# A change to a kernel

A Trainium2 kernel in Tile. Each change is traced through the code before it is run; then its result is given, and at the end why.

## The inputs

From the reference program:

~~~python
D_MODEL = 1024
BATCH = 1
SEQ = 256
DEPTH = 2
HEAD_DIM = 64
Q_BLOCK = 128
GLA_HEADS = 4
GLA_DK = 64
GLA_DV = 128
GLA_GATE_RANK = 16
GLA_GATE_TAU = 16.0
GLA_CHUNK = 64
DSA_HEADS = 8
IDX_HEADS = 8
IDX_DIM = 64
DSA_TOPK_MAX = 256
FOX_HEADS = 8
FORGET_BIAS_MEAN = 2.0
DIL_HEADS = 8
DIL_PATTERNS = ((128, 1), (512, 4), (2048, 16))
REL_BUCKETS = 32
REL_MAX_DIST = 2048
REL_HEADS = 8
D_FF = 2816
N_EXPERTS = 8
TOP_K = 2
D_FF_EXPERT = 3584
ALPHA = (2 * DEPTH) ** 0.25
BETA = (8 * DEPTH) ** -0.25
LN_EPS = 1e-5
AB_SPLITS = (GLA_HEADS * GLA_DK, GLA_HEADS * GLA_DK, GLA_HEADS * GLA_DV, GLA_HEADS * GLA_DV, GLA_GATE_RANK,
             DSA_HEADS * HEAD_DIM, DSA_HEADS * HEAD_DIM, DSA_HEADS * HEAD_DIM,
             IDX_HEADS * IDX_DIM, IDX_DIM, IDX_HEADS)
CD_SPLITS = (FOX_HEADS * HEAD_DIM, FOX_HEADS * HEAD_DIM, FOX_HEADS * HEAD_DIM, FOX_HEADS,
             DIL_HEADS * HEAD_DIM, DIL_HEADS * HEAD_DIM, DIL_HEADS * HEAD_DIM)
W_AB = sum(AB_SPLITS)
def setup_inputs(seed=0):
    out = dict(first_inputs(seed))
    for name, value in second_inputs(seed + 1).items():
        if name != "x":
            out[name + "_2"] = value
    return out
def setup_inputs(seed=0):
    import zlib
    import numpy as np
    out = dict(_drawn_inputs(seed))
    spreads = {}
    factors = {'b_gate_a': 4.054,
     'g_norm_a': 8.0,
     'b_forget': 33.664,
     'mix_norm_g_2': 5.167,
     'conv_b_2': 9.813,
     'conv_ln_g_2': 18.81,
     'conv_ln_b_2': 19.562,
     'ffn_norm_g_2': 3.972,
     'final_norm_g_2': 7.738}
    for name, (base, spread) in spreads.items():
        noise = np.random.default_rng([zlib.crc32(name.encode()), seed]).standard_normal(out[name].shape)
        drawn = base * np.exp(spread * noise) if base else spread * noise
        out[name] = jnp.asarray(drawn.astype(out[name].dtype))
    for name, factor in factors.items():
        out[name] = (out[name] * factor).astype(out[name].dtype)
    return out
~~~

## The kernel

This version passes the check below. Parts that the changes do not touch are left out, as marked.

~~~python
import math
from contextlib import ExitStack
import numpy as np
import concourse.bass as bass
import concourse.tile as tile
from concourse import mybir
from concourse._compat import with_exitstack
F32 = mybir.dt.float32
F32R = mybir.dt.float32r
BF16 = mybir.dt.bfloat16
I32 = mybir.dt.int32
U32 = mybir.dt.uint32
AF = mybir.ActivationFunctionType
ALU = mybir.AluOpType
AX = mybir.AxisListType
P = 128
D = 1024
T = 256
NEG = -1e30
ALPHA = 4.0 ** 0.25
FF = 2816
FFE = 3584
NE = 8
R_RAW = 3
N_SPLIT = 3
AHEAD = 2
NATIVE2 = ()
class Stream:
    def __init__(self, tc, raw_pool, pool, blocks, n_raw=R_RAW, n_split=N_SPLIT, ahead=AHEAD, native=()):
        self.tc, self.nc = tc, tc.nc
        self.raw_slots = [(raw_pool, "wraw")] * n_raw
        self.split_slots = [pool] * n_split
        self.blocks, self.native = blocks, native
        self.base_ahead = ahead
        self.ready, self.raws = [], []
        self.n_raw = self.n_used = 0
        self.more_raw = self.more_split = ([], 0)
        self.first = False
    def more(self, blocks, *pools):
        self.more_raw = ([(p, t) for p, t, n in pools for _ in range(n)], self.n_used + blocks)
    def wider(self, blocks, pool, n):
        self.more_split = ([pool] * n, self.n_used + blocks)
    @staticmethod
    def _slot(base, more, i):
        slots = base + more[0] if i < more[1] else base
        return slots[i % len(slots)]
    def _load(self):
        pool, tag = self._slot(self.raw_slots, self.more_raw, self.n_raw)
        raw = pool.tile([P, 2048], F32, tag=tag, name="wraw")
        for c in self._parts(self.n_raw):
            self.nc.sync.dma_start(raw[:, c], self.blocks[self.n_raw][:, c])
        self.n_raw += 1
        self.raws.append(raw)
    def _parts(self, i):
        return [slice(0, 2048)] if i else [slice(0, 1024), slice(1024, 2048)]
    def _split(self):
        nc = self.nc
        i = self.n_used + len(self.ready)
        raw = self.raws.pop(0)
        if i in self.native:
            self.ready.append((raw, None))
            return
        pool = self._slot(self.split_slots, self.more_split, i)
        wh = pool.tile([P, 2048], F32R, tag="wh", name="wh")
        wl = pool.tile([P, 2048], F32R, tag="wl", name="wl")
        for c in self._parts(i):
            nc.scalar.activation(wh[:, c], raw[:, c], AF.Copy)
            nc.vector.tensor_tensor(wl[:, c], raw[:, c], wh[:, c].bitcast(F32), op=ALU.subtract)
        self.ready.append((wh, wl))
    def take(self):
        if self.first:
            with self.tc.high_priority():
                self._fill()
        else:
            self._fill()
        self.n_used += 1
        return self.ready.pop(0)
    def _fill(self):
        n = len(self.blocks)
        deep = len(self.raw_slots)
        if self.n_used < self.more_raw[1]:
            deep = max(deep, min(deep + len(self.more_raw[0]), self.more_raw[1] - self.n_used))
        while self.n_raw < min(self.n_used + deep, n):
            self._load()
        ahead = self.base_ahead
        if self.n_used < self.more_split[1]:
            ahead += len(self.more_split[0])
        while self.n_used + len(self.ready) < min(self.n_used + 1 + ahead, self.n_raw):
            self._split()
@with_exitstack
def tile_model(ctx, tc, io, out, upto=None):
    nc = tc.nc
    cp = ctx.enter_context(tc.tile_pool(name="cp", bufs=1))
    xp = ctx.enter_context(tc.tile_pool(name="xp", bufs=6))
    rawp = ctx.enter_context(tc.tile_pool(name="rawp", bufs=R_RAW))
    wp = ctx.enter_context(tc.tile_pool(name="wp", bufs=N_SPLIT))
    sp = ctx.enter_context(tc.tile_pool(name="sp", bufs=4))
    ps = ctx.enter_context(tc.tile_pool(name="ps", bufs=1, space=bass.MemoryType.PSUM))
    def ffn_order(w1, w3, w2, n, lag=1):
        r = []
        for j in range(n):
            r += [w1[j], w3[j]]
            if j >= lag:
                r.append(w2[j - lag])
        return r + [w2[j] for j in range(n - lag, n)]
    NF, NM = FF // 256, FFE // 256
# ... lines 107 to 111 left out
    order += moe_order
    second = len(order)
    order += [io["w_in2"][i] for i in range(10)] + [io["w_out2"][i] for i in range(4)]
    order += ffn_order(io["w1_2"], io["w3_2"], io["w2_2"], NF)
    ws = Stream(tc, rawp, wp, order, native=[second + i for i in NATIVE2])
    groups = {"acc": (0, 1, 2, 3), "mm": (4, 5, 6, 7), "lg4": (0, 1, 2, 3), "lg": (2, 3), "ppt": (4, 5), "po": (6,),
              "pj": (7,), "acc0": (0, 1), "acc1": (2, 3)}
    turns = {g: 0 for g in groups}
    def bank(group, name):
        i = groups[group][turns[group] % len(groups[group])]
        turns[group] += 1
        return ps.tile([P, 512], F32, tag="bank%d" % i, name=name)
    def mmt(name="mm"):
        return bank("mm", name)
    def mm(o, l, r, start, stop):
        nc.tensor.matmul(o, l, r, start=start, stop=stop, skip_group_check=True)
    def mm3(o, lh, ll, rh, rl, start, stop):
        mm(o, lh, rh, start, False)
        mm(o, lh, rl, False, False)
        mm(o, ll, rh, False, stop)
    def split_to(oh, ol, src):
        nc.scalar.activation(oh, src, AF.Copy)
        nc.vector.tensor_tensor(ol, src, oh.bitcast(F32), op=ALU.subtract)
    def tok(tt):
        return slice(tt * P, (tt + 1) * P)
    def half(nh):
        return slice(nh * 512, (nh + 1) * 512)
    def load_const(pool, name):
        ap = io[name]
        t = pool.tile(list(ap.shape), F32, tag=name, name=name, bufs=1)
        nc.gpsimd.dma_start(t, ap)
        return t
    def bcast(pool, ap, name):
        t = pool.tile([P, D], F32, tag=name, name=name, bufs=1)
        nc.gpsimd.dma_start(t, ap.partition_broadcast(P))
        return t
    def ln_params(pool, gi):
        return bcast(pool, io["ln_g"][gi], "lng"), bcast(pool, io["ln_b"][gi], "lnb")
    def transpose_tile(src, tt, oh, ol, full=None, group="mm"):
        for kk in range(2):
            pt = bank(group, "ptr")
            for j in range(4):
                k = kk * 4 + j
                nc.tensor.transpose(pt[:, tok(j)], src[:, tok(k)], ident)
            v = pt.rearrange("p (j t) -> p j t", j=4)
            ks = slice(kk * 4, kk * 4 + 4)
            split_to(oh[:, ks, tok(tt)], ol[:, ks, tok(tt)], v)
            if full is not None:
                nc.scalar.activation(full[:, ks, tok(tt)], v, AF.Copy)
    def new_xT():
        h = xp.tile([P, 8, T], F32R, tag="b8", name="xTh")
        l = xp.tile([P, 8, T], F32R, tag="b8", name="xTl")
        return h, l
    def new_oT():
        h = xp.tile([P, 8, T], F32R, tag="b8", name="oTh")
        l = xp.tile([P, 8, T], F32R, tag="b8", name="oTl")
        return h, l
    def take8():
        return [w if w is None else w.rearrange("p (k n) -> p k n", k=8) for w in ws.take()]
    def take2():
        return [w.rearrange("p (k n) -> p k n", k=2) for w in ws.take()]
    def proj_cols(xT, full=None, group="mm"):
        wh, wl = take8()
        o = bank(group, "pc")
        for ct in range(2):
            for k in range(8):
                oc = o[:, ct * 256:(ct + 1) * 256]
                if wl is None:
                    mm(oc, wh[:, k, tok(ct)], full[:, k, :], k == 0, k == 7)
                else:
                    mm3(oc, wh[:, k, tok(ct)], wl[:, k, tok(ct)], xT[0][:, k, :], xT[1][:, k, :], k == 0, k == 7)
        return o.rearrange("p (c t) -> p c t", c=2)
    def proj_tok(xT, n=1, group="mm"):
        w_ = [take8() for _ in range(n)]
        o_ = [bank(group, "pt") for _ in range(n)]
        for tt in range(2):
            for (wh, wl), o in zip(w_, o_):
                for k in range(8):
                    mm3(o[:, tt * 256:(tt + 1) * 256], xT[0][:, k, tok(tt)], xT[1][:, k, tok(tt)],
                        wh[:, k, :], wl[:, k, :], k == 0, k == 7)
        o_ = [o.rearrange("p (c t) -> p c t", c=2) for o in o_]
        return o_ if n > 1 else o_[0]
    def proj_small(xT, w, name):
        o = mmt("psm")
        for k in range(8):
            for i, (a, b) in enumerate(((0, 0), (0, 1), (1, 1), (1, 0))):
                mm(o[:8, :T], w[a][:, k, :], xT[b][:, k, :], k == 0 and i == 0, k == 7 and i == 3)
        s_ = sp.tile([8, T], F32, tag="psm", name="psm", bufs=1)
        nc.vector.tensor_copy(s_, o[:8, :T])
        r = mmt(name)[:, :16].rearrange("p (t h) -> p t h", t=2)
        for tt in range(2):
            nc.tensor.transpose(r[:, tt, :], s_[:, tok(tt)], ident[:8, :8])
        return r
    def out_mms(acc, oT, w, k0, tt, first, last):
        for kk in range(2):
            for nh in range(2):
                mm3(acc[nh], oT[0][:, k0 + kk, tok(tt)], oT[1][:, k0 + kk, tok(tt)],
                    w[0][:, kk, half(nh)], w[1][:, kk, half(nh)], first and kk == 0, last and kk == 1)
    def new_acc(t):
        return [bank("acc%d" % t, "acc%d" % nh) for nh in range(2)]
    def rstd_of(var, eps, scale=1.0, n=1):
        v = sp.tile([P, n], F32, tag="rs_a%d" % n, name="rs_a")
        nc.gpsimd.tensor_scalar(v, var, scale, eps, op0=ALU.mult, op1=ALU.add)
        r = sp.tile([P, n], F32, tag="rs_b%d" % n, name="rs_b")
        nc.gpsimd.tensor_tensor(r, v, mhalf[:, :n], op=ALU.pow)
        return r
    def residual_ln(pool, x, acc, params, xn, tt, xT):
        with tc.high_priority():
            _residual_ln(pool, x, acc, params, xn, tt, xT)
    def _residual_ln(pool, x, acc, params, xn, tt, xT):
        g, b = params
        r = pool.tile([P, D], F32, tag="r", name="r", bufs=2)
        s2 = sp.tile([P, 2], F32, tag="s2", name="s2")
# ... lines 225 to 227 left out
        nmu = sp.tile([P, 1], F32, tag="nmu", name="nmu")
        nc.vector.scalar_tensor_tensor(nmu, s2[:, 0:1], s2[:, 1:2], mrow, op0=ALU.add, op1=ALU.mult)
        ss = sp.tile([P, 1], F32, tag="ss", name="ss")
        nc.scalar.activation(xn[:, tt], r, AF.Square, bias=nmu, scale=1.0, accum_out=ss)
        rs = rstd_of(ss, 1e-5, 1.0 / D)
        for nh in range(2):
            c = half(nh)
            nc.vector.scalar_tensor_tensor(r[:, c], r[:, c], nmu, g[:, c], op0=ALU.add, op1=ALU.mult)
            nc.vector.scalar_tensor_tensor(xn[:, tt, c], r[:, c], rs, b[:, c], op0=ALU.mult, op1=ALU.add)
        transpose_tile(xn[:, tt], tt, *xT, group="acc%d" % tt)
    def rms_tile(pool, h, g, o):
        ss = sp.tile([P, 1], F32, tag="ss", name="ss")
        nc.scalar.activation(o, h, AF.Square, accum_out=ss)
        rs = rstd_of(ss, 1e-6, 1.0 / D)
        nc.vector.scalar_tensor_tensor(o, h, rs, g, op0=ALU.mult, op1=ALU.mult)
    def ffn(fp, fr, fw, xT, n, finish):
        accs = [new_acc(0), new_acc(1)]
        ws.more(3 * n, (fr, "wraw", 4))
        ws.wider(3 * n, fw, 1)
        ws.first = False
        def silu(h1):
            s1 = fp.tile([P, 2, 256], F32, tag="s1", name="s1")
            nc.scalar.activation(s1, h1, AF.Silu)
            return s1
        def gate(s1, h3):
            a = fp.tile([P, 2, 256], F32, tag="a", name="a")
            nc.vector.tensor_tensor(a, s1, h3, op=ALU.mult)
            return a
        def turn(a):
            pt = mmt("pa")
            for ft in range(2):
                for tt in range(2):
                    nc.tensor.transpose(pt[:, tok(ft * 2 + tt)], a[:, tt, tok(ft)], ident)
            ah = fp.tile([P, 2, T], F32R, tag="ah", name="ah")
            al = fp.tile([P, 2, T], F32R, tag="al", name="al")
            split_to(ah, al, pt.rearrange("p (f t) -> p f t", f=2))
            return ah, al
        h1, h3 = proj_tok(xT, 2)
        a = gate(silu(h1), h3)
        for j in range(1, n):
            s1 = silu(proj_tok(xT))
            aT = turn(a)
            a = gate(s1, proj_tok(xT))
            w = take2()
            if j < n - 1:
                for tt in range(2):
                    out_mms(accs[tt], aT, w, 0, tt, j == 1, False)
        w1 = take2()
        out_mms(accs[0], aT, w, 0, 0, False, False)
        aT1 = turn(a)
        out_mms(accs[0], aT1, w1, 0, 0, False, True)
        finish(0, accs[0])
        out_mms(accs[1], aT, w, 0, 1, False, False)
        out_mms(accs[1], aT1, w1, 0, 1, False, True)
        finish(1, accs[1])
    def make_rows(mk, oh, table, which):
        pb = mmt("pb")
        mm(pb[:8, :384], tabs[:, table, :], oh, True, True)
        sb = mk([8, 384], "sb")
        nc.vector.tensor_copy(sb, pb[:8, :384])
        scr = tc.dram_tile([8, 384], F32, name="scr%d" % which)
        nc.gpsimd.dma_start(scr, sb)
        rows = tc.dram_tile([P, 3072], F32, name="rows%d" % which)
        nc.gpsimd.dma_start(rows, scr.rearrange("h m -> (h m)").partition_broadcast(P))
        return rows
    def load_strip(pool, rows):
        st = pool.tile([P, 8, 256], F32, tag="strip", name="strip")
        src = bass.AP(tensor=rows.tensor, offset=rows.offset + 127, ap=[[3071, P], [384, 8], [1, 256]])
        nc.gpsimd.dma_start(st, src)
        return st
    def attention(mk, mkT, qT, kT, v, strip, extra, oT, k0, lg="lg", on_act=False):
        zs = {}
        def scores(tt, q):
            S = P * (tt + 1)
            lgs = [bank(lg, "lg").rearrange("p (i s) -> p i s", i=2) for _ in range(2)]
            for i in range(2):
                hp = 2 * q + i
                for j in range(2):
                    r = slice(j * 64, j * 64 + 64)
                    mm(lgs[j][:, i, :S], qT[r, hp, tok(tt)], kT[r, hp, :S], True, extra is None)
                if extra:
                    for j in range(2):
                        l, r = extra(hp * 2 + j, tt)
                        mm(lgs[j][:, i, :S], l, r, False, True)
            zs[tt, q] = []
            for j in range(2):
                z = mk([P, 2, 256], "z")
                mx = sp.tile([P, 2], F32, tag="mx", name="mx")
                nm = sp.tile([P, 2], F32, tag="nm", name="nm")
                sm = sp.tile([P, 2], F32, tag="sm", name="sm")
                rs = sp.tile([P, 2], F32, tag="rsm", name="rsm")
                for i in range(2):
                    h = (2 * q + i) * 2 + j
                    nc.vector.tensor_tensor_reduce(z[:, i, :S], lgs[j][:, i, :S], strip(h)[:, 256 - S:], 1.0, -3e38,
                                                   op0=ALU.add, op1=ALU.max, accum_out=mx[:, i:i + 1])
                nc.vector.tensor_scalar(nm, mx, -1.0, None, op0=ALU.mult)
                for i in range(2):
                    nc.scalar.activation(z[:, i, :S], z[:, i, :S], AF.Exp, bias=nm[:, i:i + 1], scale=1.0,
                                         accum_out=sm[:, i:i + 1])
                nc.vector.reciprocal(rs, sm)
                for i in range(2):
                    if on_act:
                        nc.scalar.activation(z[:, i, :S], z[:, i, :S], AF.Copy, scale=rs[:, i:i + 1])
                    else:
                        nc.vector.tensor_scalar(z[:, i, :S], z[:, i, :S], rs[:, i:i + 1], None, op0=ALU.mult)
                zs[tt, q].append(z)
        def values(tt, q):
            pTs = []
            for z in zs.pop((tt, q)):
                pt = bank("ppt", "ppt")
                for i in range(2):
                    for st in range(tt + 1):
                        nc.tensor.transpose(pt[:, tok(i * (tt + 1) + st)], z[:, i, tok(st)], ident)
                pT = mkT([P, 4 * P], "pT")
                n = 2 * (tt + 1) * P
                nc.scalar.activation(pT[:, :n], pt[:, :n], AF.Copy)
                pTs.append(pT)
            po = bank("po", "po")[:, :T].rearrange("p (i t) -> p i t", i=2)
            for i in range(2):
                for st in range(tt + 1):
                    for j in range(2):
                        h = (2 * q + i) * 2 + j
                        mm(po[j * 64:(j + 1) * 64, i, :], v[:, st, h * 64:(h + 1) * 64],
                           pTs[j][:, tok(i * (tt + 1) + st)], st == 0, st == tt)
            c = slice(k0 + 2 * q, k0 + 2 * q + 2)
            split_to(oT[0][:, c, tok(tt)], oT[1][:, c, tok(tt)], po)
        return scores, values
    STEPS = ((0, 0), (0, 1), (1, 0), (1, 1))
    class Mix:
        def __init__(self, oT, finish):
            self.oT, self.finish = oT, finish
            self.w, self.acc = [], [None, None]
        def part(self, tt, i):
            if i == 0:
                self.acc[tt] = new_acc(tt)
            if i == len(self.w):
                self.w.append(take2())
            out_mms(self.acc[tt], self.oT, self.w[i], 2 * i, tt, i == 0, i == 3)
            if i == 3:
                self.finish(tt, self.acc[tt])
    def neg_log_sigmoid(mk, o, xin, shape):
        ab, e, u, c = [mk(shape, "ls" + n) for n in ("ab", "e", "u", "c")]
        eng = nc.vector
        nc.scalar.activation(ab, xin, AF.Abs)
        nc.scalar.activation(c, xin, AF.Copy)
        nc.scalar.activation(e, ab, AF.Exp, scale=-1.0)
        eng.tensor_tensor(ab, ab, c, op=ALU.subtract)
        eng.tensor_scalar(u, e, 1.0, None, op0=ALU.add)
        eng.tensor_scalar(c, u, -1.0, None, op0=ALU.add)
        eng.tensor_tensor(e, e, c, op=ALU.subtract)
        nc.scalar.activation(u, u, AF.Ln)
        nc.scalar.activation(c, u, AF.Exp, scale=-1.0)
# ... lines 380 to 383 left out
    def stop(name, t):
        if upto == name:
            for tt in range(2):
                nc.sync.dma_start(out[tok(tt), :], t[:, tt, :])
            return True
        return False
    x = xp.tile([P, 2, D], F32, tag="b8", name="x0")
    ident = cp.tile([P, P], F32, tag="ident", name="ident")
    with tc.high_priority():
        nc.sync.dma_start(x[:, 0], io["x"][0:P, :])
        nc.sync.dma_start(ident, io["c_ident"])
        nc.sync.dma_start(x[:, 1], io["x"][P:2 * P, :])
    mhalf = cp.tile([P, 4], F32, tag="mhalf", name="mhalf")
    nc.gpsimd.memset(mhalf, -0.5)
    mrow = cp.tile([P, 1], F32, tag="mrow", name="mrow")
    nc.gpsimd.memset(mrow, -1.0 / D)
    xT = new_xT()
    for tt in range(2):
# ... lines 402 to 405 left out
    nident = cp.tile([P, P], BF16, tag="nident", name="nident")
    nc.vector.tensor_scalar(nident, ident, NEG, None, op0=ALU.mult)
    with tc.tile_pool(name="l0", bufs=1) as lp:
        def t2(shape, name):
            return lp.tile(shape, F32, tag="t2", name=name, bufs=4)
        oT = new_oT()
        sel = lp.tile([P, 2, 256], BF16, tag="sel", name="sel")
        qT = lp.tile([P, 4, T], F32, tag="qT", name="qT")
        kT = lp.tile([P, 4, T], F32, tag="kT", name="kT")
        vb = lp.tile([P, 2, 512], F32, tag="vb", name="vb")
        with tc.tile_pool(name="gla", bufs=1) as gp:
            def g2(shape, name):
                return gp.tile(shape, F32, tag="g2", name=name, bufs=4)
# ... lines 419 to 421 left out
            gnorm = gp.tile([P, P], F32, tag="gnorm", name="gnorm")
            nc.gpsimd.dma_start(gnorm, io["g_norm"].partition_broadcast(P))
            oh = t2([33, 384], "oh")
            nc.gpsimd.dma_start(oh, io["c_oh"][:, 0, :])
            ws.first = True
            misc = proj_cols(xT)
            kiT = gp.tile([P, T], F32, tag="kiT", name="kiT")
            nc.scalar.activation(kiT, misc[:, 0, :], AF.Copy)
            gw = gp.tile([P, T], F32, tag="gw", name="gw")
            nc.gpsimd.memset(gw[0:32, :], 1.0)
            nc.vector.tensor_copy(gw[0:16, :], misc[0:16, 1, :])
            nc.vector.tensor_copy(gw[32:40, :], misc[32:40, 1, :])
            qiT = gp.tile([P, 4, T], F32, tag="qiT", name="qiT")
# ... lines 435 to 437 left out
            wi = gp.tile([P, 2, 8], F32, tag="wi", name="wi")
# ... lines 439 to 444 left out
            for tt in range(2):
                S = P * (tt + 1)
                sc = gp.tile([P, 256], F32, tag="sc", name="sc", bufs=2)
# ... lines 448 to 463 left out
                for r in range(8):
                    m8 = sp.tile([P, 8], F32, tag="m8", name="m8")
# ... lines 466 to 476 left out
            nc.scalar.activation(qaT, proj_cols(xT), AF.Copy, scale=0.125)
            nc.scalar.activation(kaT, proj_cols(xT), AF.Copy)
            va = gp.tile([P, 2, 512], F32, tag="va", name="va")
            for i in range(2):
                nc.scalar.activation(va[:, :, i * 256:(i + 1) * 256], proj_tok(xT), AF.Copy)
            sg = gp.tile([P, 2, 512], F32, tag="sg", name="sg")
            for i in range(2):
# ... lines 484 to 487 left out
            for tt in range(2):
                QK = gp.tile([P, 2, 7, P], F32, tag="QK", name="QK")
                QX = gp.tile([P, 2, P], F32, tag="QX", name="QX", bufs=2)
                E2 = gp.tile([P, 2, 8, P], F32, tag="E2", name="E2")
                for pr in range(2):
                    gt = g[:, tt, tok(pr)]
                    for hf in range(2):
                        pe = mmt("pe")
                        if hf == 0:
                            mm(pe, gt, cE[:, 0:4, :], True, True)
                        else:
                            mm(pe[:, :384], gt, cE[:, 4:7, :], True, True)
                            mm(pe[:, 384:], gt, cE[:, 7 + tt, :], True, True)
                        nc.scalar.activation(E2[:, pr, hf * 4:(hf + 1) * 4, :], pe.rearrange("p (l t) -> p l t", l=4), AF.Exp)
                for lv in range(7):
# ... lines 503 to 506 left out
                    nc.vector.tensor_tensor(ov[:, :, :, 1, :], ev[:, :, :, 1, :], qv[:, :, :, 1, :], op=ALU.mult)
                nc.vector.tensor_tensor(QX, E2[:, :, 7, :], (kaT if tt == 0 else qaT)[:, :, tok(tt)], op=ALU.mult)
                xl.append(QX)
                at = t2([P, 4, P], "AT")
                nc.gpsimd.memset(at, 0.0)
                for lp2 in range(4):
                    pas = [bank("acc", "pA").rearrange("p (l a t) -> p l a t", l=2, a=2) for _ in range(2)]
                    for l in range(2):
                        lv = lp2 * 2 + l
                        for pr in range(2):
                            for j in range(2):
                                r = slice(j * 64, j * 64 + 64)
                                if lv < 7:
                                    mm(pas[j][:, l, pr, :], QK[r, pr, lv, :], QK[r, pr, lv, :], True, True)
                                else:
                                    mm(pas[j][:, l, pr, :], kaT[r, pr, tok(tt)], qaT[r, pr, tok(tt)], True, True)
                    for j in range(2):
# ... lines 524 to 528 left out
            for i in range(2):
                nc.scalar.activation(qT[:, 2 * i:2 * i + 2, :], proj_cols(xT), AF.Copy, scale=0.125)
            cross = g2([P, 4, P], "cross")
            pxs = [mmt("pX")[:, :T].rearrange("p (a t) -> p a t", a=2) for _ in range(2)]
# ... lines 533 to 538 left out
            for tt in range(2):
# ... lines 540 to 545 left out
                ss = sp.tile([P, 4], F32, tag="ssg", name="ssg")
                o_s = g2([P, 4, P], "o_s")
                sq = g2([P, P], "sq")
                nc.scalar.activation(o_s, po.rearrange("p (h v) -> p h v", h=4), AF.Copy)
                for h in range(4):
                    nc.scalar.activation(sq, o_s[:, h, :], AF.Square, accum_out=ss[:, h:h + 1])
                rs = rstd_of(ss, 1e-5, 1.0 / P, n=4)
                for h in range(4):
                    nc.vector.scalar_tensor_tensor(o_s[:, h, :], o_s[:, h, :], rs[:, h:h + 1], sg[:, tt, tok(h)],
                                                   op0=ALU.mult, op1=ALU.mult)
                pt = mmt("pgt")
                for h in range(4):
                    nc.tensor.transpose(pt[:, tok(h)], o_s[:, h, :], ident)
                split_to(oT[0][:, 0:4, tok(tt)], oT[1][:, 0:4, tok(tt)], pt.rearrange("p (h t) -> p h t", h=4))
            for i in range(2):
                nc.scalar.activation(kT[:, 2 * i:2 * i + 2, :], proj_cols(xT), AF.Copy)
        with tc.tile_pool(name="t0", bufs=1) as tp, tc.tile_pool(name="t0w", bufs=2) as wo:
            lnp = ln_params(tp, 0)
            oh = tp.tile([33, 2, 384], F32, tag="oh", name="oh")
            nc.gpsimd.dma_start(oh, io["c_oh"][:, 1:3, :])
            ws.wider(6, wo, 2)
            xn = xp.tile([P, 2, D], F32, tag="b8", name="xn")
            xT2 = new_xT()
            scores, values = attention(t2, lambda sh, n: tp.tile(sh, F32, tag="r", name=n, bufs=2), qT, kT, vb,
                                       lambda h: strip[:, h, :], lambda h, tt: (nident, sel[:, tt, :P * (tt + 1)]), oT, 4)
            mix = Mix(oT, lambda tt, acc: residual_ln(tp, x, acc, lnp, xn, tt, xT2))
            for i in range(2):
                scores(0, i)
                nc.scalar.activation(vb[:, :, i * 256:(i + 1) * 256], proj_tok(xT, group="pj"), AF.Copy)
            values(0, 0)
            mix.part(0, 0)
# ... lines 577 to 579 left out
            scores(1, 1)
            ws.first = False
            mix.part(0, 2)
            values(1, 0)
# ... lines 584 to 588 left out
            x = xn
            rows += [make_rows(t2, oh[:, i, :], i, i + 1) for i in range(2)]
    if stop("l0mix", x):
        return
    with tc.tile_pool(name="f0", bufs=2) as fp, tc.tile_pool(name="f0r", bufs=4) as fr, tc.tile_pool(name="f0w", bufs=1) as fw:
        lnp = ln_params(fp, 1)
        xn = xp.tile([P, 2, D], F32, tag="b8", name="xn")
# ... lines 596 to 600 left out
    with tc.tile_pool(name="l1", bufs=1) as lp:
        def t2(shape, name):
            return lp.tile(shape, F32, tag="t2", name=name, bufs=6)
        strip = load_strip(lp, rows[1])
        oT = new_oT()
        ws.first = True
        with tc.tile_pool(name="fox", bufs=1) as gp:
            cF = load_const(gp, "c_F")
            bf = gp.tile([P, 8], F32, tag="bf", name="bf")
# ... lines 610 to 612 left out
            wfh = gp.tile([P, 8, 8], F32R, tag="wfh", name="wfh")
            wfl = gp.tile([P, 8, 8], F32R, tag="wfl", name="wfl")
            split_to(wfh, wfl, wfr)
            R16 = gp.tile([16, 256], F32, tag="R16", name="R16")
            L16 = gp.tile([16, 8, 256], F32, tag="L16", name="L16")
            def forget():
                pf = proj_small(xT, (wfh, wfl), "pf")
                fb = gp.tile([P, 2, 8], F32, tag="fb", name="fb")
                nc.vector.tensor_tensor(fb, pf, bf[:, None, :].to_broadcast([P, 2, 8]), op=ALU.add)
                L = gp.tile([P, 2, 2, 16], F32, tag="L", name="L")
                nc.gpsimd.memset(L, 0.0)
                neg_log_sigmoid(lambda sh, n: gp.tile(sh, F32, tag=n, name=n), L[:, :, 0, 0:8], fb, [P, 2, 8])
                nc.vector.tensor_scalar(L[:, :, 1, 8:16], L[:, :, 0, 0:8], -1.0, None, op0=ALU.mult)
                for s, o in ((0, None), (1, None)):
# ... lines 627 to 629 left out
                    if s == 0:
                        nc.vector.tensor_scalar(R16, pF[:16, :256], c16[:, 0:1], None, op0=ALU.add)
                    else:
                        for h in range(8):
                            nc.vector.tensor_scalar(L16[:, h, :], pF[:16, :256], c16[:, 1:2], c16[:, 2 + h:3 + h],
                                                    op0=ALU.add, op1=ALU.mult)
            qT = gp.tile([P, 4, T], F32, tag="qT", name="qT")
            kT = gp.tile([P, 4, T], F32, tag="kT", name="kT")
            v = gp.tile([P, 2, 512], F32, tag="v", name="v")
            qT2 = lp.tile([P, 4, T], F32, tag="qT", name="qT2")
            kT2 = lp.tile([P, 4, T], F32, tag="kT", name="kT2")
            v2 = lp.tile([P, 2, 512], F32, tag="v", name="v2")
            def cols(t, i, scale, group="mm"):
                nc.scalar.activation(t[:, 2 * i:2 * i + 2, :], proj_cols(xT, group=group), AF.Copy, scale=scale)
            for i, o in enumerate(proj_tok(xT, 2)):
                nc.scalar.activation(v[:, :, i * 256:(i + 1) * 256], o, AF.Copy)
            for i, o in enumerate(proj_tok(xT, 2)):
                nc.scalar.activation(v2[:, :, i * 256:(i + 1) * 256], o, AF.Copy)
            forget()
            for i in range(2):
# ... lines 650 to 661 left out
            values(*STEPS[3])
        with tc.tile_pool(name="t1", bufs=1) as tp, tc.tile_pool(name="t1w", bufs=2) as wo:
            lnp = ln_params(tp, 2)
            ws.wider(4, wo, 2)
            xn = xp.tile([P, 2, D], F32, tag="b8", name="xn")
            xT = new_xT()
            scores, values = attention(t2, t2, qT2, kT2, v2, lambda h: strip[:, h, :], None, oT, 4)
            mix = Mix(oT, lambda tt, acc: residual_ln(tp, x, acc, lnp, xn, tt, xT))
            scores(0, 0)
            mix.part(0, 0)
            scores(0, 1)
            values(0, 0)
            mix.part(0, 1)
            scores(1, 0)
            values(0, 1)
            ws.first = False
            mix.part(0, 2)
            scores(1, 1)
            values(1, 0)
# ... lines 681 to 687 left out
    with tc.tile_pool(name="moe", bufs=1) as mp, tc.tile_pool(name="moe2", bufs=2) as m2, ExitStack() as mctx:
# ... lines 689 to 691 left out
        wrh = mp.tile([P, 8, 8], F32R, tag="wrh", name="wrh")
        wrl = mp.tile([P, 8, 8], F32R, tag="wrl", name="wrl")
        split_to(wrh, wrl, wrr)
        pr = proj_small(xT, (wrh, wrl), "pr")
        lgt = mp.tile([P, 2, 8], F32, tag="lgt", name="lgt")
        sel = mp.tile([P, 2, 8], F32, tag="msel", name="msel")
        comb = mp.tile([P, 2, 8], F32, tag="comb", name="comb")
        for tt in range(2):
            nc.vector.tensor_copy(lgt[:, tt, :], pr[:, tt, :])
            m8 = sp.tile([P, 8], F32, tag="m8", name="m8")
            nc.vector.max(m8, lgt[:, tt, :])
            t8 = sp.tile([P, 8], F32, tag="t8", name="t8")
            nc.gpsimd.memset(t8, 3e38)
            nc.vector.tensor_copy(t8[:, 0:2], m8[:, 0:2])
            wk = sp.tile([P, 8], F32, tag="wk", name="wk")
            nc.vector.match_replace(wk, t8, lgt[:, tt, :], -3e38)
            nc.vector.tensor_scalar(sel[:, tt, :], wk, -3e38, None, op0=ALU.is_equal)
            nm = sp.tile([P, 1], F32, tag="nm1", name="nm1")
            nc.vector.tensor_scalar(nm, m8[:, 0:1], -1.0, None, op0=ALU.mult)
            ex = sp.tile([P, 8], F32, tag="ex8", name="ex8")
            nc.scalar.activation(ex, lgt[:, tt, :], AF.Exp, bias=nm, scale=1.0)
            dn = sp.tile([P, 1], F32, tag="dn", name="dn")
            nc.vector.tensor_tensor(ex, ex, sel[:, tt, :], op=ALU.mult)
            nc.vector.tensor_reduce(dn, ex, axis=AX.X, op=ALU.add)
            rd = sp.tile([P, 1], F32, tag="rd", name="rd")
# ... lines 717 to 721 left out
        mm(pq[:, 1, :], tri[:, 1, :], sel[:, 0, :], False, True)
        pos = mp.tile([P, 2, 8], F32, tag="pos", name="pos")
        off = mp.tile([P, 2, 8], F32, tag="off", name="off")
        nc.vector.tensor_scalar(off, sel, -1e4, 1e4, op0=ALU.mult, op1=ALU.add)
        nc.vector.tensor_tensor(pos, pq, off, op=ALU.add)
        xh = xp.tile([P, 2, D], F32R, tag="b8", name="xh")
        xl_ = xp.tile([P, 2, D], F32R, tag="b8", name="xl")
        y = xp.tile([P, 2, D], F32, tag="b8", name="y")
        for tt in range(2):
            split_to(xh[:, tt], xl_[:, tt], x[:, tt])
            nc.scalar.activation(y[:, tt], x[:, tt], AF.Copy, scale=ALPHA)
        def gather(e, base):
            Pm = m2.tile([P, 2, P], F32R, tag="Pm", name="Pm")
            for tt in range(2):
                nc.vector.tensor_scalar(Pm[:, tt, :], iota[:, base:base + P], pos[:, tt, e:e + 1], None, op0=ALU.is_equal)
            xg = m2.tile([P, D], F32, tag="xg", name="xg", bufs=1)
            for nh in range(2):
                pgx = mmt("pgx")
                for tt in range(2):
                    mm(pgx, Pm[:, tt, :], xh[:, tt, half(nh)], tt == 0, False)
                    mm(pgx, Pm[:, tt, :], xl_[:, tt, half(nh)], False, tt == 1)
                nc.scalar.activation(xg[:, half(nh)], pgx, AF.Copy)
            eT = (m2.tile([P, 8, P], F32R, tag="eTh", name="eTh"), m2.tile([P, 8, P], F32R, tag="eTl", name="eTl"))
            for kk in range(2):
                pgt = mmt("pgt")
                for j in range(4):
                    nc.tensor.transpose(pgt[:, tok(j)], xg[:, tok(kk * 4 + j)], ident)
                ks = slice(kk * 4, kk * 4 + 4)
                split_to(eT[0][:, ks, :], eT[1][:, ks, :], pgt.rearrange("p (j t) -> p j t", j=4))
            ppt = mmt("ppm")
            for tt in range(2):
                nc.tensor.transpose(ppt[:, tok(tt)], Pm.bitcast(F32)[:, tt, :], ident)
            PT = m2.tile([P, 2, P], F32R, tag="PT", name="PT")
            nc.vector.tensor_copy(PT, ppt[:, :T].rearrange("p (t s) -> p t s", t=2))
            return eT, PT
        def scatter(e, PT, acc):
            oh_ = m2.tile([P, 2, 512], F32R, tag="oeh", name="oeh", bufs=1)
            ol_ = m2.tile([P, 2, 512], F32R, tag="oel", name="oel", bufs=1)
            for nh in range(2):
                split_to(oh_[:, nh], ol_[:, nh], acc[nh])
            for tt in range(2):
                for nh in range(2):
                    py = mmt("py")
                    mm(py, PT[:, tt, :], oh_[:, nh], True, False)
                    mm(py, PT[:, tt, :], ol_[:, nh], False, True)
                    nc.vector.scalar_tensor_tensor(y[:, tt, half(nh)], py, comb[:, tt, e:e + 1], y[:, tt, half(nh)],
                                                   op0=ALU.mult, op1=ALU.add)
        def experts(st, base):
            eTs, accs_ = {0: gather(0, base)}, {}
            def down(e, j, aT):
                if j == 0:
                    accs_[e] = new_acc(e % 2)
                wh, wl = [w.rearrange("p (k n) -> p k n", k=2) for w in st.take()]
                for kk in range(2):
                    for nh in range(2):
                        mm3(accs_[e][nh], aT[0][:, kk, :], aT[1][:, kk, :], wh[:, kk, half(nh)], wl[:, kk, half(nh)],
                            j == 0 and kk == 0, j == NM - 1 and kk == 1)
                if j == NM - 1:
                    with tc.high_priority():
                        scatter(e, eTs.pop(e)[1], accs_.pop(e))
            def turn(a):
                pt = mmt("mpt")
                for ft in range(2):
                    nc.tensor.transpose(pt[:, tok(ft)], a[:, tok(ft)], ident)
                ah = m2.tile([P, 2, P], F32R, tag="mah", name="mah")
                al = m2.tile([P, 2, P], F32R, tag="mal", name="mal")
                split_to(ah, al, pt[:, :256].rearrange("p (f t) -> p f t", f=2))
                return ah, al
            gated, turned = None, None
            for e in range(NE):
                for j in range(NM):
                    eT, _ = eTs[e]
                    hh = mmt("hh")
                    nxt = None
                    for w in range(2):
                        wh, wl = [w_.rearrange("p (k n) -> p k n", k=8) for w_ in st.take()]
                        for k in range(8):
                            mm3(hh[:, w * 256:(w + 1) * 256], eT[0][:, k, :], eT[1][:, k, :], wh[:, k, :], wl[:, k, :],
                                k == 0, k == 7)
                        if w == 0 and gated is not None:
                            nxt = (gated[0], gated[1], turn(gated[2]))
                    s1 = m2.tile([P, 256], F32, tag="ms1", name="ms1")
                    nc.scalar.activation(s1, hh[:, :256], AF.Silu)
                    a = m2.tile([P, 256], F32, tag="ma", name="ma")
                    nc.vector.tensor_tensor(a, s1, hh[:, 256:], op=ALU.mult)
                    if turned is not None:
                        down(*turned)
                    if j == NM - 4 and e + 1 < NE:
                        eTs[e + 1] = gather(e + 1, base)
                    gated, turned = (e, j, a), nxt
            nxt = (gated[0], gated[1], turn(gated[2]))
            down(*turned)
            down(*nxt)
        pc = mmt("pcnt")[:, :8]
        mm(pc, tri[:, 1, :], sel[:, 0, :], True, False)
        mm(pc, tri[:, 1, :], sel[:, 1, :], False, True)
        cnt = mp.tile([P, 1], F32, tag="cnt", name="cnt")
        nc.vector.tensor_reduce(cnt, pc, axis=AX.X, op=ALU.max)
        cnti = mp.tile([P, 1], I32, tag="cnti", name="cnti")
        nc.vector.tensor_copy(cnti, cnt)
        with tc.tile_pool(name="moer", bufs=4) as mr:
            ws.first = False
            ws.more(3 * NE * NM, (mr, "wraw", 4), (xp, "b8", 3))
            experts(ws, 0)
        lnpool = mctx.enter_context(tc.tile_pool(name="lnm", bufs=1))
        lnp = ln_params(lnpool, 3)
        mixg = bcast(lnpool, io["mix_g"], "mixg")
        rv = nc.values_load(cnti[0:1, 0:1], min_val=0, max_val=256)
        with tc.If(rv > P):
            with tc.tile_pool(name="over", bufs=1) as op:
                experts(Stream(tc, op, op, moe_order, 1, 1, 0), P)
        x = xp.tile([P, 2, D], F32, tag="b8", name="x4")
        xT = new_xT()
        xTf = xp.tile([P, 8, T], F32, tag="b8", name="xTf") if NATIVE2 else None
        g, b = lnp
        with tc.tile_pool(name="rms1", bufs=2) as tp:
            with tc.high_priority():
                for tt in range(2):
                    st = sp.tile([P, 2, 6], F32, tag="bnst", name="bnst")
                    for nh in range(2):
                        nc.vector.bn_stats(st[:, nh, :], y[:, tt, half(nh)])
                    mv = sp.tile([P, 2], F32, tag="bnmv", name="bnmv")
                    nc.vector.bn_aggr(mv, st)
                    rs = rstd_of(mv[:, 1:2], 1e-5)
                    nc.vector.scalar_tensor_tensor(y[:, tt], y[:, tt], mv[:, 0:1], g, op0=ALU.subtract, op1=ALU.mult)
                    nc.vector.scalar_tensor_tensor(x[:, tt], y[:, tt], rs, b, op0=ALU.mult, op1=ALU.add)
                    if upto != "l1":
                        u = tp.tile([P, D], F32, tag="u", name="u")
                        rms_tile(tp, x[:, tt], mixg, u)
                        transpose_tile(u, tt, *xT, full=xTf)
    if stop("l1", x):
        return
    with tc.tile_pool(name="s1", bufs=1) as lp:
        def t2(shape, name):
            return lp.tile(shape, F32, tag="t2", name=name, bufs=6)
        cw = load_const(lp, "conv_w")
        cpar = load_const(lp, "conv_p")
        strip = load_strip(lp, rows[2])
        c512 = lp.tile([P, P], F32, tag="c512", name="c512")
        nc.gpsimd.memset(c512, 1.0 / 512.0)
        ones = lp.tile([P, P], F32, tag="ones", name="ones")
        nc.gpsimd.memset(ones, 1.0)
        oT = new_oT()
        ug = lp.tile([P, 4, 30 + T], F32, tag="ug", name="ug")
        nc.gpsimd.memset(ug[:, :, 0:30], 0.0)
        ga = lp.tile([P, 4, T], F32, tag="ga", name="ga")
        cv = lp.tile([P, 4, T], F32, tag="cv", name="cv")
        ws.first = True
        for ct in range(4):
            o = proj_cols(xT, xTf)
            nc.scalar.activation(ga[:, ct, :], o[:, 0, :], AF.Sigmoid)
            nc.vector.tensor_tensor(ug[:, ct, 30:], ga[:, ct, :], o[:, 1, :], op=ALU.mult)
        qT = lp.tile([P, 4, T], F32, tag="qT", name="qT")
        kT = lp.tile([P, 4, T], F32, tag="kT", name="kT")
        for i in range(2):
            nc.scalar.activation(qT[:, 2 * i:2 * i + 2, :], proj_cols(xT, xTf), AF.Copy, scale=0.125)
        for i in range(2):
            nc.scalar.activation(kT[:, 2 * i:2 * i + 2, :], proj_cols(xT, xTf), AF.Copy)
        v = lp.tile([P, 2, 512], F32, tag="v", name="v")
        scores, values = attention(t2, t2, qT, kT, v, lambda h: strip[:, h, :], None, oT, 0, on_act=True)
        def conv(ct):
            nc.scalar.activation(cv[:, ct, :], ug[:, ct, 0:T], AF.Identity, bias=cpar[:, 0, ct:ct + 1], scale=cw[:, ct, 0:1])
            for j in range(1, 31):
                nc.vector.scalar_tensor_tensor(cv[:, ct, :], ug[:, ct, j:j + T], cw[:, ct, j:j + 1], cv[:, ct, :],
                                               op0=ALU.mult, op1=ALU.add)
        for i, step in enumerate(STEPS):
            conv(i)
            scores(*step)
            if i < 2:
                nc.scalar.activation(v[:, :, i * 256:(i + 1) * 256], proj_tok(xT, group="pj"), AF.Copy)
            if i:
                values(*STEPS[i - 1])
        with tc.tile_pool(name="t2", bufs=1) as tp, tc.tile_pool(name="t2w", bufs=1) as wo:
            ffng = bcast(tp, io["ffn_g"], "ffng")
            ws.wider(4, wo, 1)
            xn = xp.tile([P, 2, D], F32, tag="b8", name="h1")
            xT = new_xT()
            def finish(tt, acc):
                for nh in range(2):
                    nc.vector.tensor_tensor(xn[:, tt, half(nh)], x[:, tt, half(nh)], acc[nh], op=ALU.add)
                u = tp.tile([P, D], F32, tag="u", name="u", bufs=2)
                rms_tile(tp, xn[:, tt], ffng, u)
                transpose_tile(u, tt, *xT, group="acc%d" % tt)
            mix = Mix(oT, finish)
            pmu = bank("pj", "pmu")
            for ct in range(4):
                mm(pmu[:, :T], c512, cv[:, ct, :], ct == 0, ct == 3)
            nc.vector.tensor_tensor(cv, cv, pmu[:, None, :T].to_broadcast([P, 4, T]), op=ALU.subtract)
            nc.scalar.activation(ga, cv, AF.Square)
            values(*STEPS[3])
# ... lines 912 to 916 left out
            vr = sp.tile([P, 2], F32, tag="vr", name="vr")
            nc.vector.tensor_copy(vr, pvr[:, 0:2])
            rs = rstd_of(vr, 1e-5, n=2)
            mix.part(0, 1)
            dg = lp.tile([P, 2, P], F32, tag="dg", name="dg")
            prs = bank("pj", "prs")
            for tt in range(2):
                nc.vector.tensor_scalar(dg[:, tt, :], ident, rs[:, tt:tt + 1], None, op0=ALU.mult)
                mm(prs[:, tok(tt)], ones, dg[:, tt, :], True, True)
            nc.vector.tensor_tensor(cv, cv, prs[:, None, :T].to_broadcast([P, 4, T]), op=ALU.mult)
            for ct in range(4):
                nc.scalar.activation(cv[:, ct, :], cv[:, ct, :], AF.Silu, bias=cpar[:, 2, ct:ct + 1],
                                     scale=cpar[:, 1, ct:ct + 1])
                split_to(oT[0][:, 4 + ct, :], oT[1][:, 4 + ct, :], cv[:, ct, :])
            ws.first = False
            for part in ((1, 0), (1, 1), (0, 2), (0, 3), (1, 2), (1, 3)):
                mix.part(*part)
# ... lines 934 to 936 left out
    with tc.tile_pool(name="f2", bufs=2) as fp, tc.tile_pool(name="f2r", bufs=4) as fr, tc.tile_pool(name="f2w", bufs=1) as fw:
        fing = bcast(fp, io["fin_g"], "fing")
        def last(tt, acc):
            r = fp.tile([P, D], F32, tag="r", name="r")
            for nh in range(2):
                nc.vector.tensor_tensor(r[:, half(nh)], x[:, tt, half(nh)], acc[nh], op=ALU.add)
            o = fp.tile([P, D], F32, tag="o", name="o", bufs=1)
            rms_tile(fp, r, fing, o)
            nc.sync.dma_start(out[tok(tt), :], o)
        ffn(fp, fr, fw, xT, NF, last)
def _buckets(max_dist, dist):
    f = np.float32
    d = np.maximum(dist, 1).astype(f)
    large = 16 + (np.log(d / f(16)) / f(math.log(max_dist / 16)) * f(16)).astype(np.int32)
    large = np.minimum(large, 31)
    return np.where(dist < 16, np.maximum(dist, 0), large)
def _constants():
# ... lines 954 to 960 left out
    E = np.zeros((P, 9, P), f)
    M = np.zeros((P, 8, P), f)
# ... lines 963 to 984 left out
    F = np.zeros((P, 384), f)
# ... lines 986 to 1001 left out
def _kn(w):
    n = w.shape[1] // 256
    return np.ascontiguousarray(w.reshape(8, P, n, 256).transpose(2, 1, 0, 3)).reshape(n, P, 2048)
def _k2(w):
    n = w.shape[0] // 256
    return np.ascontiguousarray(w.reshape(n, 2, P, 1024).transpose(0, 2, 1, 3)).reshape(n, P, 2048)
# ... lines 1008 to 1050 left out
def build(arrays, upto=None):
    import concourse.bacc as _bacc
    nc = _bacc.Bacc("TRN2", target_bir_lowering=False, num_devices=1)
    io = {n: nc.dram_tensor("in_" + n + "_dram", a.shape, mybir.dt.from_np(a.dtype), kind="ExternalInput").ap()
          for n, a in arrays.items()}
    out = nc.dram_tensor("out_0_dram", (T, D), F32, kind="ExternalOutput").ap()
    with tile.TileContext(nc) as tc:
        tile_model(tc, io, out, upto)
    return nc
def kernel(**inputs):
    from concourse.bass_utils import run_bass_kernel_spmd as _run
    arrays = _layout(inputs)
    nc = build(arrays)
    r = _run(nc, [{"in_" + n + "_dram": a for n, a in arrays.items()}], core_ids=[0])
    return r.results[0]["out_0_dram"].reshape(1, T, D)
~~~

## The check

Each version is built for the chip and then run in the instruction-level simulator with its race detector on. The run must end, and the outputs must be finite and agree with the reference within bounds. A version can fail by a data race, a semaphore race, a deadlock, NaN or inf, wrong values, a read of memory that it has not written, or a refusal by the build. The simulator fills memory that was never written with NaN and refuses most reads of bytes that still belong to an earlier tile. Tile gives a tile its slot at its first write; tiles of one tag take their slots in the order in which the code first writes them, while other ready work may be reordered; a deadlock over slots is found when the kernel is built. The race detector takes semaphore waits and drains, with what follows from them, as order. Queue order serves between TensorE's matmuls and transposes, except in the row-tile case below; on another engine it does not order a compute instruction's write after an earlier compute instruction's read, whatever the distance. It also counts as data races, when nothing orders them, two engines on one PSUM bank and 32-partition quadrant, reads included; two matmuls from different row tiles of one tiling mode into one bank and quadrant; and two Pool instructions in which different Q7 cores both read or both write the same 16 partitions, the cores being counted from each operand's start partition. A wait on an engine's compute instruction covers its earlier compute instructions. Most reads of SBUF or PSUM bytes last written under another tensor's name are refused, padding included.

## Change 1, to the kernel above

~~~diff
--- before.py
+++ after.py
@@ -36,6 +36,8 @@
         self.n_raw = self.n_used = 0
         self.more_raw = self.more_split = ([], 0)
         self.first = False
+        self.limit = len(blocks)
+        self.after = []
     def more(self, blocks, *pools):
         self.more_raw = ([(p, t) for p, t, n in pools for _ in range(n)], self.n_used + blocks)
     def wider(self, blocks, pool, n):
@@ -63,10 +65,21 @@
         pool = self._slot(self.split_slots, self.more_split, i)
         wh = pool.tile([P, 2048], F32R, tag="wh", name="wh")
         wl = pool.tile([P, 2048], F32R, tag="wl", name="wl")
-        for c in self._parts(i):
-            nc.scalar.activation(wh[:, c], raw[:, c], AF.Copy)
-            nc.vector.tensor_tensor(wl[:, c], raw[:, c], wh[:, c].bitcast(F32), op=ALU.subtract)
+        with ExitStack() as queued:
+            for ins in self.after:
+                queued.enter_context(self.tc.issue_after(ins.ins))
+            for c in self._parts(i):
+                nc.scalar.activation(wh[:, c], raw[:, c], AF.Copy)
+                nc.vector.tensor_tensor(wl[:, c], raw[:, c], wh[:, c].bitcast(F32), op=ALU.subtract)
         self.ready.append((wh, wl))
+    def hold(self, n=0):
+        self.limit = self.n_used + n
+    def resume(self, after=(), n=None):
+        self.after = after
+        if n is not None:
+            self.hold(n)
+            self._fill()
+        self.limit = self.n_used + n if n is not None else len(self.blocks)
     def take(self):
         if self.first:
             with self.tc.high_priority():
@@ -85,7 +98,7 @@
         ahead = self.base_ahead
         if self.n_used < self.more_split[1]:
             ahead += len(self.more_split[0])
-        while self.n_used + len(self.ready) < min(self.n_used + 1 + ahead, self.n_raw):
+        while self.n_used + len(self.ready) < min(self.n_used + 1 + ahead, self.n_raw, self.limit):
             self._split()
 @with_exitstack
 def tile_model(ctx, tc, io, out, upto=None):
@@ -131,7 +144,7 @@
         mm(o, ll, rh, False, stop)
     def split_to(oh, ol, src):
         nc.scalar.activation(oh, src, AF.Copy)
-        nc.vector.tensor_tensor(ol, src, oh.bitcast(F32), op=ALU.subtract)
+        return nc.vector.tensor_tensor(ol, src, oh.bitcast(F32), op=ALU.subtract)
     def tok(tt):
         return slice(tt * P, (tt + 1) * P)
     def half(nh):
@@ -239,7 +252,7 @@
         ss = sp.tile([P, 1], F32, tag="ss", name="ss")
         nc.scalar.activation(o, h, AF.Square, accum_out=ss)
         rs = rstd_of(ss, 1e-6, 1.0 / D)
-        nc.vector.scalar_tensor_tensor(o, h, rs, g, op0=ALU.mult, op1=ALU.mult)
+        return nc.vector.scalar_tensor_tensor(o, h, rs, g, op0=ALU.mult, op1=ALU.mult)
     def ffn(fp, fr, fw, xT, n, finish):
         accs = [new_acc(0), new_acc(1)]
         ws.more(3 * n, (fr, "wraw", 4))
@@ -668,6 +681,7 @@
             scores, values = attention(t2, t2, qT2, kT2, v2, lambda h: strip[:, h, :], None, oT, 4)
             mix = Mix(oT, lambda tt, acc: residual_ln(tp, x, acc, lnp, xn, tt, xT))
             scores(0, 0)
+            ws.hold(4)
             mix.part(0, 0)
             scores(0, 1)
             values(0, 0)
@@ -728,8 +742,9 @@
         xl_ = xp.tile([P, 2, D], F32R, tag="b8", name="xl")
         y = xp.tile([P, 2, D], F32, tag="b8", name="y")
         for tt in range(2):
-            split_to(xh[:, tt], xl_[:, tt], x[:, tt])
+            done = split_to(xh[:, tt], xl_[:, tt], x[:, tt])
             nc.scalar.activation(y[:, tt], x[:, tt], AF.Copy, scale=ALPHA)
+        ws.resume([done], 1)
         def gather(e, base):
             Pm = m2.tile([P, 2, P], F32R, tag="Pm", name="Pm")
             for tt in range(2):
@@ -822,6 +837,8 @@
         with tc.tile_pool(name="moer", bufs=4) as mr:
             ws.first = False
             ws.more(3 * NE * NM, (mr, "wraw", 4), (xp, "b8", 3))
+            ws.resume()
+            ws.limit = second
             experts(ws, 0)
         lnpool = mctx.enter_context(tc.tile_pool(name="lnm", bufs=1))
         lnp = ln_params(lnpool, 3)
@@ -847,7 +864,10 @@
                     nc.vector.scalar_tensor_tensor(x[:, tt], y[:, tt], rs, b, op0=ALU.mult, op1=ALU.add)
                     if upto != "l1":
                         u = tp.tile([P, D], F32, tag="u", name="u")
-                        rms_tile(tp, x[:, tt], mixg, u)
+                        done = rms_tile(tp, x[:, tt], mixg, u)
+                        if tt == 0:
+                            ws.resume([done])
+                            ws._fill()
                         transpose_tile(u, tt, *xT, full=xTf)
     if stop("l1", x):
         return
~~~

### Trace

1. The hunks in the diff's order.
 - `__init__` adds `limit = len(blocks)` and `after = []`.
 - `_split` wraps its ScalarE and VectorE pair in `issue_after(ins.ins)` contexts. The tags wh and wl and the raw slots stay the same.
 - `hold` and `resume` set `limit` and `after`; with `n`, `resume` also runs `_fill`.
 - `_fill` bounds splits by `self.limit`; loads are not bounded.
 - `split_to` and `rms_tile` now return their last VectorE instruction.
 - The l1 mix gets `ws.hold(4)`. The MoE gets `ws.resume([done], 1)` after the xh/xl split, then `ws.resume()` and `ws.limit = second` before `experts`.
 - In rms1, at tt == 0, `ws.resume([done])` and `ws._fill()` run inside high priority.
 - No bank, shape or semaphore is written by hand.

2. Block numbers. The list's first lines are left out, so counts come from the takes and widths. Layer 0 has AB width 3672, giving 15 blocks of 256, then 4 output blocks. The first ffn has 3*11 = 33. Layer 1 has 12 projection blocks, with the forget columns going through `wfr`, then 4 output blocks. MoE would then start at M = 68 and hold 3*8*14 = 336 blocks, so `second` = 404. The arguments below use 68 for illustration; the relation second = M + 336 comes from `order += moe_order` directly before `second = len(order)`.

3. Can the hold starve a take, so that `self.ready.pop(0)` meets an empty list? At `ws.hold(4)` n_used is 64, so limit is 68. Four `take2()` calls follow, one per i in Mix, because `part` takes only when `i == len(self.w)` and i runs 0 to 3. Some of those calls are in lines left out, but `ws.wider(4, wo, 2)` gives the same number.
 - First take: n_used 64, loads reach 67, and splits may go to min(69, 67, 68) = 67.
 - Second: n_raw 68, all four split.
 - Third: n_raw 69, block 68 stays raw.
 - Last: n_used 67, n_raw 70, and ready holds block 67, which is popped.
 n_used becomes 68, ready is empty, raws are [68, 69]. `pop` always finds an entry.

4. `ws.resume([done], 1)`. `hold(1)` makes limit 69. `_fill` has deep 3, since the f0 `more` has expired, so it loads block 70 into the rawp slot of 67, already split. It then splits 68 alone. Which pool does 68 use? The `wider` bound is 64 + 4 = 68, `i < more[1]` is false, and wp is chosen, not the closed t1w. Its VectorE subtraction is placed behind `done`, the xl_ subtraction for tt = 1. Does `done` need anything from block 68? It needs x, xh and a b8 slot, whose earlier holders are freed by the mix and router, none of which take 68. No cycle forms.

5. The first take in `experts`. State: ready [68], raws [69, 70], n_raw 71. `more` makes its bound 68 + 336 = 404 and deep is 10, so blocks 71 to 77 are loaded before any further split is traced. Slots by i % 10: 71 and 72 go to rawp, 73 to 76 to moer, 77 to b8.
 Block 71 reuses the rawp slot of 68. Block 72 needs the slot of 69, whose split stands later in the code. Is this a slot deadlock?
 Load 72 waits for the release of raw 69. Split 69 needs only raw 69 (loaded) and the next wh and wl slots: wp has 3, 68 holds one, and the earlier blocks have been consumed by the mix. `ws.resume()` has set `after` to (), so it gets no `issue_after` edge of its own. Split 69 does not depend on load 72, so it is ready work that goes ahead, and the slot frees. Had the numbering put three blocks on rawp, the third would wait on split 70, which fits the third wp slot. The wait ends either way.

6. A middle take: n_used 200, loads reach 209, splits reach 202. Block 209's slot index is that of 199, split long before. The limit 404 does not bind. At n_used 402, n_raw is 405 and splits stop at 404. At n_used 403, n_raw is 406 and ready holds block 403; it is popped. n_used ends at 404, with ready empty and raws [404, 405], both beyond the `more` bound and so in rawp, not in the closing moer or in b8.

7. The conditional overflow builds its own Stream with `limit` equal to its own block count and `after` empty, so its bound is its old one. Blocks 404 and 405 stay in rawp across the If. Does anything inside the If need their slots? It uses pools `over`, m2, mp, xp, cp and ps, not rawp or wp. No holder waits across the block.

8. rms1 at tt == 0. `ws.resume([done])` restores limit to the full list. `_fill`: n_used 404 is not below the `more` bound, so deep is 3 and block 406 is loaded into the oldest rawp slot. The last two rawp tiles are 404 and 405, so that slot belonged to a block already split. Then 404, 405 and 406 are split into wp, whose three slots are freed by the last MoE matmuls. The VectorE halves queue behind `done`, which needs bn_stats, rs, mixg and u, none from a split. The first s1 take then finds ready full and pops 404.

9. `after` stays [done] through s1 and f2. Each later VectorE split gets an edge to an instruction already earlier on its queue: an ordering edge, pointing backward only. Could such an edge replace a data wait? It is added beside the traced raw/wh/wl dependences, and the accesses themselves are those of before. No wait is removed.

10. Operands and values. The ScalarE copy and VectorE subtraction are unchanged in dtype and memory. A returned instruction is used as `ins.ins`; the printed lines do not define that attribute, so the builder's interface is not settled here. The two rms calls outside rms1 and the other `split_to` calls ignore the return. In rms1 `done` is assigned before use, and in the MoE the loop leaves tt = 1's value. Blocks are consumed in the same order, so the arithmetic is the same.

11. Weighing. No race or value change has a route: only split timing moves. The riskiest new access is the load of block 72 over raw 69 before that split is traced; it closes because the split needs only raw 69 and a free wp slot, with `after` cleared by `ws.resume()`. The remaining doubt is the builder's handling of that wait and of the `ins.ins` handle. The forecast is that the version passes.

Verdict before the run: it passes the check (chance of passing: 85 in 100).

### Result

The version passed the check.

## Why change 1 passed

A near version read memory that it had not written, or went out of bounds:

~~~text
RuntimeError: Attempt to read data for sbuf tensor xTf_26319 (id: 3619) accessed memory that's potentially conflicting with
  - xl_5130 (line 742, id: 585)
~~~

From that version to this one:

~~~diff
--- before.py
+++ after.py
@@ -25,5 +25,5 @@
 N_SPLIT = 3
 AHEAD = 2
-NATIVE2 = (0,1)
+NATIVE2 = ()
 class Stream:
     def __init__(self, tc, raw_pool, pool, blocks, n_raw=R_RAW, n_split=N_SPLIT, ahead=AHEAD, native=()):
@@ -866,7 +866,7 @@
                         u = tp.tile([P, D], F32, tag="u", name="u")
                         done = rms_tile(tp, x[:, tt], mixg, u)
-                    if tt == 0:
-                        ws.resume([done])
-                        ws._fill()
+                        if tt == 0:
+                            ws.resume([done])
+                            ws._fill()
                         transpose_tile(u, tt, *xT, full=xTf)
     if stop("l1", x):
~~~

The easiest place to break it was the new `if tt == 0:` in rms1, set directly before `transpose_tile(u, tt, *xT, full=xTf)`. In the passing version the transpose stands beside that `if`, under `if upto != "l1"`, so it runs for both `tt` and writes `tok(0)` and `tok(1)`.

In the near version the `if` sits one level out, and the unmoved transpose line becomes part of its body. For `tt == 1` nothing is transposed. With `NATIVE2 = (0,1)`, `xTf` exists in tag `b8`, and `proj_cols` reads `full[:, k, :]` over all 256 columns. Columns 128 to 255 still hold the earlier `b8` tile, which is the message's `xTf_26319` against `xl_5130`.

The rule is the check's: most reads of bytes that still belong to an earlier tile are refused, and this one, a matmul operand's, was. `NATIVE2 = ()` alone would likely only move the refused read to `xTh` and `xTl`, which miss the same half (not run).

The holds are sound as well: the four mix takes end with block 67, `ws.resume([done], 1)` splits 68 only, `ws.resume()` clears `after` before `experts`, and the last `ws.resume([done])` lifts the limit of 404.

On a chip. No chip run of this version is shown, and a pass in the simulator leaves that open.

The trace in hindsight. Steps 3 to 6 and 8 decided it, by showing that every take finds a split block and that load 72 waits only for split 69. Step 11's "only split timing moves" is too narrow, since the loads of blocks 70 and 406 (steps 4 and 8) are also traced earlier than before; The recount gives 68, 336 and 404 as in step 2, and slots 1, 2, 3 to 6 and 7 for blocks 71 to 77. Step 8 followed the `tt == 0` branch but never asked whether the transpose after it still runs for `tt == 1`, which is where the near version broke. Steps 2 and 3 leaned on left-out lines for the block order and the four mix takes. The pass settles step 10's doubt about `ins.ins` and step 11's about the builder's handling of the slot wait.

To carry over. When a conditional is inserted before an existing statement in a loop over token tiles, check by indentation that the statement still runs on every trip, and that every half of a tile in a reused slot is written before a full-width read.
